# A change to a kernel

A Trainium2 kernel in raw Bass. Each change is traced through the code before it is run; then its result is given, and at the end why.

## The inputs

From the reference program:

~~~python
D_MODEL = 1024
BATCH = 1
SEQ = 128
DEPTH = 1
DEC_BATCH = 1
DEC_SEQ = 256
PAST_LEN = 128
GRID_W = 64
EPS = 1e-6
GLA_HEADS = 4
GLA_DK = 64
GLA_DV = 128
GLA_GATE_RANK = 16
GLA_GATE_NORM = 16.0
GLA_CHUNK = 32
GLA_KEY_W = GLA_HEADS * GLA_DK
GLA_VAL_W = GLA_HEADS * GLA_DV
MLA_HEADS = 4
Q_LORA = 256
KV_LORA = 128
NOPE_DIM = 64
ROPE_DIM = 32
V_DIM = 128
QK_DIM = NOPE_DIM + ROPE_DIM
MLA_OUT_W = MLA_HEADS * V_DIM
ROPE_THETA = 10000.0
ATTN_BLOCK = 128
MIX_W = GLA_VAL_W + MLA_OUT_W
IN_WIDTHS = (GLA_KEY_W, GLA_KEY_W, GLA_VAL_W, GLA_VAL_W, GLA_GATE_RANK, GLA_GATE_RANK, Q_LORA, KV_LORA, ROPE_DIM)
D_IN = sum(IN_WIDTHS)
N_EXPERTS = 64
TOP_K = 8
N_GROUPS = 8
TOPK_GROUPS = 4
D_EXPERT = 256
ROUTED_SCALE = 2.5
MOE_BLOCK = 128
kernel_name = 'hybrid_gla_mla_moe_diffusion_step'
~~~

The reference program's inputs, by name, type and shape:

~~~text
x_prompt: float32 [1, 128, 1024]
x_sample: float32 [1, 256, 1024]
c: float32 [1, 1024]
state_gla_fwd: float32 [1, 1, 4, 64, 128]
state_gla_bwd: float32 [1, 1, 4, 64, 128]
cache_mla_ckv: float32 [1, 1, 128, 128]
cache_mla_krope: float32 [1, 1, 128, 32]
c_ctx: float32 [1024]
w_ada: float32 [1, 1024, 6144]
b_ada: float32 [1, 6144]
g_norm1: float32 [1, 1024]
g_norm2: float32 [1, 1024]
w_in: float32 [1, 1024, 1984]
w_gk_fwd: float32 [1, 16, 256]
b_gk_fwd: float32 [1, 256]
w_gk_bwd: float32 [1, 16, 256]
b_gk_bwd: float32 [1, 256]
g_gla_out: float32 [1, 128]
g_q_lora: float32 [1, 256]
w_uq: float32 [1, 256, 384]
g_kv_lora: float32 [1, 128]
w_ukv: float32 [1, 128, 768]
g_qk_q: float32 [1, 96]
g_qk_k: float32 [1, 96]
w_out: float32 [1, 1024, 1024]
w_router: float32 [1, 1024, 64]
b_router: float32 [1, 64]
w_exp_gate: float32 [1, 64, 1024, 256]
w_exp_up: float32 [1, 64, 1024, 256]
w_exp_down: float32 [1, 64, 256, 1024]
w_sh_gate: float32 [1, 1024, 256]
w_sh_up: float32 [1, 1024, 256]
w_sh_down: float32 [1, 256, 1024]
~~~

## The kernel

This version passes the check below. Parts that the changes do not touch are left out, as marked.

~~~python
from contextlib import ExitStack
import numpy as np
import concourse.bass as bass
from concourse import mybir
F32 = mybir.dt.float32
F32R = mybir.dt.float32r
BF16 = mybir.dt.bfloat16
I32 = mybir.dt.int32
ALU = mybir.AluOpType
ACT = mybir.ActivationFunctionType
AX = mybir.AxisListType
P = 128
D = 1024
NC = D // P
NT = 3
TOK = NT * P
# ... lines 17 to 21 left out
NE, NG, TOPG, TOPK, DE = 64, 8, 4, 8, 256
# ... lines 23 to 26 left out
SLOT = 64
QTR = 32
QPU = P // QTR
PAIR = 2 * P
WIDE = 13
PINNED = (0, 1)
FREE = NE - len(PINNED)
NMAIN = NE // 2
NOVER = 56
NUNIT = NMAIN + NOVER // 2
UNITS = NUNIT + 2
NJOB = NE + NOVER
QMAIN, QOVER = NMAIN * QPU, 2 * NOVER
GCOL = 2 * QPU + 2
def shape_constants():
    i = np.arange(P)
    ident = np.eye(P, dtype=np.float32)
    before = (i[:, None] <= i[None, :]).astype(np.float32)
    after = (i[:, None] >= i[None, :]).astype(np.float32)
    strict = (i[:, None] < i[None, :]).astype(np.float32)
    half = ROPE // 4
# ... lines 48 to 56 left out
    earlier = np.broadcast_to((np.arange(NG)[None, :] < np.arange(NG)[:, None]).reshape(1, NG * NG), (P, NG * NG))
    over = np.broadcast_to(np.arange(NOVER).astype(np.float32), (P, NOVER))
    percol = np.arange(P)[:, None]
    last = 2 * NE * TOK
    key = -np.arange(NE).astype(np.float32)
    key[list(PINNED)] = -last * np.arange(1, len(PINNED) + 1)
    minus = np.broadcast_to(key, (P, NE))
    slots = np.where(np.isin(i, PINNED), SLOT + QTR, SLOT)[:, None]
    unit, quarter = np.arange(NMAIN)[:, None], np.arange(QPU)[None, :]
    wide = (unit > 0) & (unit <= WIDE)
    first = quarter < np.where(wide, 3, 2)
    ranks = np.where(first, unit - 1, FREE - unit)
    ranks[0] = np.where(first[0], FREE, FREE + 1)
    rankof = np.broadcast_to(ranks.reshape(1, -1), (P, QMAIN))
    turned = np.array([0, 2, 1, 0])[None, :]
    within = np.where(wide, turned, quarter % 2).reshape(1, -1)
    qoff = np.broadcast_to(QTR * np.concatenate([within, (np.arange(QOVER) % 2)[None]], 1), (P, QMAIN + QOVER))
    step = np.broadcast_to(SLOT * np.arange(TOK // SLOT), (P, TOK // SLOT))
    four = np.broadcast_to(4 * np.arange(NOVER // 4), (P, NOVER // 4))
# ... lines 76 to 95 stand in the diff
for _n, _w in (("g_gla_out", GDV), ("g_q_lora", QL), ("g_kv_lora", KL), ("g_qk_q", QK), ("g_qk_k", QK), ("b_router", NE)):
    RW[_n] = (_o, _w)
# ... lines 98 to 103 left out
def build(nc, A, O):
    ctx = ExitStack()
    with ctx:
        base = (nc.sbuf_base + 63) // 64 * 64
        def at(name, off, shape, dt=F32):
            return nc.alloc_sbuf_tensor_at(name, shape, dt, offset=base + int(off * KB))
        def sem(name):
            return ctx.enter_context(nc.semaphore(name))
# ... lines 112 to 160 left out
        ident, strict, ones = (keep[:, k * P:(k + 1) * P] for k in range(3))
# ... lines 162 to 172 left out
        def sm(*shape):
            n = int(np.prod(shape))
            a = small[:, small_used[0]:small_used[0] + n]
            small_used[0] += n
            if len(shape) == 2:
                a = a.rearrange("p (a b) -> p a b", b=shape[1])
            if len(shape) == 3:
                a = a.rearrange("p (a b c) -> p a b c", b=shape[1], c=shape[2])
            return a
# ... lines 182 to 205 left out
        ps = ctx.enter_context(nc.psum_tensor("ps", [P, 8, 512], F32))
# ... lines 207 to 212 left out
        S = {n: sem(n) for n in names}
# ... lines 214 to 218 left out
        xtmp = at("xtmp", 118, [P, D])
        w_router = at("w_router", 122, [P, NC, NE])
        x1 = at("x1", 46, [P, NT, D])
# ... lines 222 to 229 stand in the diff
        sh_a = [at(f"sh_a{t}", 58 + t, [P, DE]) for t in range(NT)]
        sh_aT = [at(f"sh_aT{t}", (201, 202, 123)[t], [P, 2, P]) for t in range(NT)]
        acc = at("acc", 34, [P, NT, D])
# ... lines 233 to 235 left out
        jobs = at("jobs", 9.5, [1, NJOB + 2], I32)
# ... lines 237 to 242 left out
        xs = at("xs", 62, [P, NC, PAIR])
# ... lines 244 to 247 left out
        first_pick = at("first_pick", 193, [P, NT, P], F32R)
# ... lines 249 to 255 left out
        def lc(n):
            return late[:, LCW[n][0]:LCW[n][0] + LCW[n][1]]
# ... lines 258 to 263 stand in the diff
            n = int(np.prod(shape))
            a = rt[:, rt_used[0]:rt_used[0] + n]
# ... lines 266 to 285 left out
        pcmp = rtile(NOVER // 4)
        slots = sm(4)
# ... lines 288 to 293 stand in the diff
        ss3, v3, r3, t3 = sm(NT), sm(NT), sm(NT), sm(NT)
# ... lines 295 to 302 stand in the diff
        gu_in = [sem(f"gu_in{k}") for k in range(2)]
        dn_in = [sem(f"dn_in{k}") for k in range(2)]
# ... lines 305 to 339 left out
        SPLIT = WIDE // 2 + 1
        AFTER = (5, SPLIT, 9)
# ... lines 342 to 348 left out
        def _(sp):
# ... lines 350 to 477 left out
            n_pairs = sp.value_load(jobs[0:1, NJOB:NJOB + 1], min_val=NMAIN // 2, max_val=NUNIT // 2)
# ... lines 479 to 487 left out
        def _(pe):
            def mm(out, l, r, first, last):
                return nc.tensor.matmul(out, l, r, start=first, stop=last)
# ... lines 491 to 569 left out
            first, second = range(NC // 2), range(NC // 2, NC)
# ... lines 571 to 786 left out
            def shared_up(t, cs=range(NC)):
                if cs[0] == 0:
                    pe.wait_ge(S["shgu_in"], 32)
                    pe.wait_ge(S["wo_sb"], wo_no[f"sg{t}"] - 2)
                o = wbank(f"sg{t}")
                for c in cs:
                    last = mm(o, h2T[:, c, t * P:(t + 1) * P], w_shgu[:, :, c, :], c == 0, c == NC - 1)
                if cs[-1] == NC - 1:
                    last.then_inc(S["wo_done"], 1)
# ... lines 796 to 801 left out
            def open_rest(n):
                if rest_no[n] > 3:
                    pe.wait_ge(S["rest_taken"], rest_no[n] - 3)
                return rbank(n)
            def shared_down(t):
                pe.wait_ge(S["shd_in"], 16)
                for n in range(2):
# ... lines 809 to 811 left out
                    last.then_inc(S["rest_done"], 1)
# ... lines 813 to 844 left out
            def gate_slots(first, bank=3):
                for k in range(first == 0, 2) if isinstance(first, int) else range(2):
                    for t in range(NT):
# ... lines 848 to 853 stand in the diff
            for t in range(NT):
                for b in range(t + 1):
# ... lines 856 to 863 left out
            mm(o[0:NE, NE:NE + 2], lc("minus")[0:1], ident[0:1, 0:2], False, True).then_inc(S["misc_done"], 1)
# ... lines 865 to 867 left out
            mm(o[0:1, 0:NE].rearrange("p (u j) -> p u j", j=2), lc("percol")[0:NE],
               ownm[0:NE].rearrange("e (u q) -> e u q", q=QPU)[:, :, 0::QPU - 1], True, True).then_inc(S["misc_done"], 1)
            pe.wait_ge(S["misc_sb"], freed_no["pos"])
            for n, z in (("tabP", posp), ("tabG", weight)):
                o = open_misc(n)
                if n == "tabG":
                    pe.wait_ge(S["weight_ready"], NT)
                for t in range(NT):
                    last = nc.tensor.transpose(o[0:NE, t * P:(t + 1) * P], z[:, t, :], ident)
                last.then_inc(S["misc_done"], 1)
            pe.wait_ge(S["first_pick"], 1)
# ... lines 879 to 885 stand in the diff
                o = open_misc(n)
# ... lines 887 to 892 left out
            shared_up(2, range(3, NC))
            pe.wait_ge(S["pick_ready"], 1)
# ... lines 895 to 900 stand in the diff
                mm(o[0:1, 0:NOVER], lc("percol")[0:NE], owner[0:NE], True, True)
                mm(o[0:1, NOVER:NOVER + 1], ntile[0:NE], ones[0:NE, 0:1], True, True).then_inc(S["rest_done"], 1)
                halves = owner[0:NE].unsqueeze(2).to_broadcast([NE, NOVER, 2])
# ... lines 904 to 908 left out
                last.then_inc(S["rest_done"], 1)
                o = open_rest("overK")
                for t in range(NT):
# ... lines 912 to 942 stand in the diff
            def down(p, half, wide):
                u = 2 * p + half
                pe.wait_ge(S["ast_ready"], u + 2)
# ... lines 946 to 952 left out
            def scatter(p, half, ks, rest_rows=0):
                i = 2 * p + half
                pe.wait_ge(S["place_ready"], i + 1)
                pe.wait_ge(S["yl_done"], 2 * i + 2)
# ... lines 957 to 968 stand in the diff
                                  ys[:, z, n * 512:(n + 1) * 512], z == 0, z == 1)
                    last.then_inc(S["scat_done"], 1)
            def scaled(k, unit, opens):
                n, t = last_order[k]
                h = slice(n * 512, (n + 1) * 512)
                if opens:
                    mm(ps[:, last_bank[k], :], place[:, unit, t * P:(t + 1) * P], yhigh[:, min(t, 1), h], True, False)
                    return mm(ps[:, last_bank[k], :], place[:, unit, t * P:(t + 1) * P], ylow[:, min(t, 1), h], False, False)
                return mm(ps[:, last_bank[k], :], place[:, unit, t * P:(t + 1) * P].bitcast(F32), yscaled[:, min(t, 1), h], False, True)
            pe.sem_inc(S["turned"], 1)
# ... lines 979 to 1045 stand in the diff
            final = pe.value_load(jobs[0:1, NJOB + 1:NJOB + 2], min_val=NMAIN // 2 - 1, max_val=NUNIT // 2 - 1)
            with pe.Fori(AFTER[2], final) as p:
                pair(p, False, AFTER_TILE[2])
# ... lines 1049 to 1064 stand in the diff
                down(p, 1, False)
                pe.wait_ge(S["place_ready"], 2 * p + 3)
# ... lines 1067 to 1070 left out
        def _(act):
            chain = [0]
            def own(i):
                chain[0] += 1
                i.then_inc(S["act_chain"], 1)
                act.wait_ge(S["act_chain"], chain[0])
# ... lines 1077 to 1082 left out
            def take(n, out, w=512, rowsn=P, scale=None):
                act.wait_ge(S["proj_done"], proj_no[n] + 1)
                i = pbank(n, w)[0:rowsn]
                if scale is None:
                    nc.scalar.copy(out, i).then_inc(S["proj_sb"], 1)
# ... lines 1088 to 1096 left out
            act.sem_inc(S["rn_ln"], 1)
            root(v1, t1, r1)
            for c in range(NC):
                act.wait_ge(S["xT_done"], c + 1)
                nc.scalar.copy(hT[:, c, :], ps[:, 4 + c % 4, 0:TOK]).then_inc(S["xT_sb"], 1)
            for t in range(NT):
                act.wait_ge(S["proj_done"], proj_no[f"mla{t}"] + 1)
                nc.scalar.copy(lrM[:, t], pbank(f"mla{t}")[:, 0:32].unsqueeze(1).to_broadcast([P, 4, 32])).then_inc(S["lr_sb"], 1)
                nc.scalar.copy(mla[:, t, :], pbank(f"mla{t}")[:, 32:448]).then_inc(S["proj_sb"], 1)
# ... lines 1106 to 1109 left out
            act.sem_inc(S["rn_ln"], 1)
# ... lines 1111 to 1139 left out
            act.sem_inc(S["proj_sb"], 1)
            def gla_copy(n, out):
                act.wait_ge(S["misc_done"], misc_no[n] + 1)
                nc.scalar.copy(out, mbank(n)).then_inc(S["misc_act"], 1)
            for t in (1, 2):
                if t == 2:
                    act.wait_ge(S["misc_done"], misc_no["p1T3"] + 1)
                for h in range(MH):
# ... lines 1148 to 1155 left out
                    act.sem_inc(S["proj_sb"], 1)
# ... lines 1157 to 1166 left out
            def norm2(t):
                if t == 2:
                    act.wait_ge(S["x1_half"], 1)
                    nc.scalar.activation(sq3[:, 0:512], x1[:, t, 0:512], ACT.Square, accum_out=ssa).then_inc(S["sq_half"], 1)
# ... lines 1171 to 1180 left out
            def scores_take(t):
# ... lines 1182 to 1184 left out
                act.sem_inc(S["hr_sb"], 1)
            def shared_silu(t):
# ... lines 1187 to 1189 left out
                nc.scalar.activation(sh_sil[:], wbank(f"sg{t}")[:, 0:DE], ACT.Silu).then_inc(S["sh_sil_ready"], 1)
            def shared_turned(t):
                act.wait_ge(S["hr_done"], hr_no[f"sa{t}"] + 1)
                nc.scalar.copy(sh_aT[t][:].rearrange("p f j -> p (f j)"), hbank(f"sa{t}", 2 * P)).then_inc(S["hr_sb"], 1)
# ... lines 1194 to 1202 left out
            act.wait_ge(S["h21_taken"], 1)
            act.sem_inc(S["hr_sb"], 1)
# ... lines 1205 to 1210 left out
            def silu(p, half):
                u = 2 * p + half
                act.wait_ge(S["up_done"], u + 1)
                act.wait_ge(S["gated"], u + 1)
                nc.scalar.activation(sil[:], ps[:, 0, 0:DE], ACT.Silu).then_inc(S["silu_done"], 1)
            def take_turned(p, half):
# ... lines 1217 to 1219 left out
                nc.scalar.copy(ast[:].rearrange("p f s -> p (f s)"), ps[:, 3, 0:2 * P]).then_inc(S["ast_ready"], 1)
            def high_y(p, half):
                u = 2 * p + half
                act.wait_ge(S["scat_done"], 6 * u + 6)
# ... lines 1224 to 1245 stand in the diff
                take_turned(p, 0)
# ... lines 1247 to 1255 stand in the diff
            act.wait_ge(S["tables_ready"], 1)
            n_pairs = act.value_load(jobs[0:1, NJOB:NJOB + 1], min_val=NMAIN // 2, max_val=NUNIT // 2)
            final = act.value_load(jobs[0:1, NJOB + 1:NJOB + 2], min_val=NMAIN // 2 - 1, max_val=NUNIT // 2 - 1)
            with act.Fori(SPLIT, final) as p:
                pair(p)
            with act.Fori(final, n_pairs) as p:
                for half in range(2):
                    silu(p, half)
                    take_turned(p, half)
                    if half == 0:
                        for k, (n, s) in enumerate(scale_order):
                            act.wait_ge(S["scaled_sb"], k + 1)
                            nc.scalar.copy(yhigh[:, s, n * 512:(n + 1) * 512], yscaled[:, s, n * 512:(n + 1) * 512]).then_inc(S["high_sb"], 1)
        @block.vector
        def _(dve):
            V = nc.vector
            chain = [0]
            def own(i):
                chain[0] += 1
                i.then_inc(S["dve_chain"], 1)
                dve.wait_ge(S["dve_chain"], chain[0])
# ... lines 1277 to 1302 left out
            V.memset(ps[:, 0, :], 0.0).then_inc(S["bank0_zero"], 1)
# ... lines 1304 to 1308 left out
            V.tensor_scalar(v1, ss1, 1.0 / D, EPS, ALU.mult, ALU.add).then_inc(S["rn_in"], 1)
# ... lines 1310 to 1313 left out
            for h in range(2):
                dve.wait_ge(S["ada1_used"], NC * (h + 1))
                V.tensor_copy(mod1[0:98, h], ps[0:98, 4 * h, 0:256]).then_inc(S["mod1_sb"], 1)
# ... lines 1317 to 1325 left out
                dve.sem_inc(S["mod_cols"], 1)
# ... lines 1327 to 1546 left out
                        V.tensor_tensor(h2[:, t, h], x1[:, t, h], mul2[s][:, h], ALU.mult).then_inc(S["xm_ready"], 1)
# ... lines 1548 to 1590 left out
                own(V.tensor_tensor(tie, tie, tc("earlier").unsqueeze(1).to_broadcast([P, n, NG * NG]), ALU.mult))
# ... lines 1592 to 1610 left out
            def weights(a, b):
# ... lines 1612 to 1617 left out
                V.scalar_tensor_tensor(weight[:, a:b], weight[:, a:b], SCALE_OUT,
                                       wsum[:, a:b].unsqueeze(2).to_broadcast([P, n, NE]), ALU.mult, ALU.mult).then_inc(S["weight_ready"], 1)
# ... lines 1620 to 1633 left out
            V.tensor_copy(h2T[:, 4:8, 2 * P:3 * P], hbank("h21").rearrange("p (c j) -> p c j", c=4)).then_inc(S["h21_taken"], 1)
# ... lines 1635 to 1638 left out
            def shared_act(t):
                dve.wait_ge(S["sh_sil_ready"], t + 1)
                V.tensor_tensor(sh_a[t][:], wbank(f"sg{t}")[:, DE:], sh_sil[:], ALU.mult).then_inc(S["wo_sb"], 1)
                dve.wait_ge(S["wo_sb"], wo_no[f"sg{t}"] + 1)
                dve.sem_inc(S["sh_a_ready"], 1)
# ... lines 1644 to 1650 left out
            V.tensor_scalar(ownm[0:NE], lc("rankof")[0:NE], rank[0:NE], None, ALU.is_equal).then_inc(S["ownm_ready"], 1)
# ... lines 1652 to 1655 left out
            dve.sem_inc(S["jobs_ready"], 1)
            off = lc("qoff").unsqueeze(1)
            dve.wait_ge(S["weight_ready"], NT)
# ... lines 1659 to 1667 left out
            V.tensor_tensor(first_pick[:].rearrange("p t (j s) -> p t j s", s=QTR),
                            slotrow[:, 0:P].rearrange("p (j s) -> p j s", s=QTR).unsqueeze(1).to_broadcast([P, NT, QPU, QTR]),
                            posq[:, :, 0:QPU].unsqueeze(3).to_broadcast([P, NT, QPU, QTR]), ALU.is_equal).then_inc(S["first_pick"], 1)
# ... lines 1671 to 1681 stand in the diff
            V.tensor_scalar(wide[0:NE], rank[0:NE], float(WIDE), float(QTR), ALU.is_lt, ALU.mult)
            own(V.tensor_scalar(narrow[0:NE], rank[0:NE], float(FREE - WIDE), float(QTR), ALU.is_ge, ALU.mult))
            own(V.scalar_tensor_tensor(cap[0:NE], wide[0:NE], lc("slots")[0:NE], narrow[0:NE], ALU.add, ALU.subtract))
            own(V.tensor_tensor(excess[0:NE], ncol[0:NE, 1:2], cap[0:NE], ALU.subtract))
            own(V.tensor_scalar(cmpc[0:NE], lc("step")[0:NE], excess[0:NE], None, ALU.is_lt))
# ... lines 1687 to 1699 left out
            def picks(p):
                cols_ = posq[:, :, bass.ds(p * 2 * QPU, 2 * QPU)] if not isinstance(p, int) else posq[:, :, p * 2 * QPU:(p + 1) * 2 * QPU]
                V.tensor_tensor(pick[:].rearrange("p t (j s) -> p t j s", s=QTR),
                                slotrow.rearrange("p (j s) -> p j s", s=QTR).unsqueeze(1).to_broadcast([P, NT, 2 * QPU, QTR]),
                                cols_.unsqueeze(3).to_broadcast([P, NT, 2 * QPU, QTR]), ALU.is_equal).then_inc(S["pick_ready"], 1)
# ... lines 1705 to 1713 stand in the diff
            V.tensor_tensor(pick[:, :, P:].rearrange("p t (j s) -> p t j s", s=QTR),
                            slotrow[:, P:].rearrange("p (j s) -> p j s", s=QTR).unsqueeze(1).to_broadcast([P, NT, QPU, QTR]),
# ... lines 1716 to 1726 stand in the diff
            dve.wait_ge(S["misc_sb"], freed_no["start"])
            ov = lc("over")[0:NE]
# ... lines 1729 to 1734 left out
            def take_slots(p):
                dve.wait_ge(S["next_ready"], p + 1)
                V.tensor_copy(slots, next_slots).then_inc(S["slots_done"], 1)
# ... lines 1738 to 1747 stand in the diff
                dve.wait_ge(S["turned"], u + 1)
                V.scalar_tensor_tensor(act_a[:], ps[:, 0, DE:2 * DE], gslot[:, half:half + 1], sil[:], ALU.mult, ALU.mult)\
# ... lines 1750 to 1760 stand in the diff
                for n in range(2):
                    dve.wait_ge(S["yh_done"], 2 * u + n + 1)
                    h = slice(n * 512, (n + 1) * 512)
                    V.tensor_tensor(ys[:, 1, h], ps[:, 1 + n, :], ys[:].bitcast(F32)[:, 0, h], ALU.subtract).then_inc(S["yl_done"], 1)
            def add_scattered(p, half):
                i = 2 * p + half
                for k in range(6):
                    dve.wait_ge(S["scat_done"], 6 * i + k + 1)
                    a = acc[:, k // 2, k % 2 * 512:(k % 2 + 1) * 512]
                    V.tensor_tensor(a, a, ps[:, 4 + (6 * half + k) % 4, :], ALU.add).then_inc(S["acc_done"], 1)
            picks(1)
            tokens(0, 1)
# ... lines 1773 to 1789 stand in the diff
                u = 2 * p + half
                dve.wait_ge(S["scat_done"], 6 * u + 6)
                for n in range(2):
                    dve.wait_ge(S["y_done"], 2 * u + n + 3)
                    h = slice(n * 512, (n + 1) * 512)
                    for s in (1, 0):
                        last = V.tensor_tensor(yscaled[:, s, h], ps[:, 1 + n, :], gt2[:, s, h], ALU.mult)
                        if half == 0:
                            last.then_inc(S["scaled_sb"], 1)
                    if half == 0:
                        dve.wait_ge(S["scaled_sb"], 2 * n + 2)
                        dve.sem_inc(S["yl_done"], 1)
                    else:
                        last.then_inc(S["yl_done"], 1)
                if half == 0:
                    for k, (n, s) in enumerate(scale_order):
                        h = slice(n * 512, (n + 1) * 512)
                        dve.wait_ge(S["high_sb"], k + 1)
                        V.tensor_tensor(ylow[:, s, h], yscaled[:, s, h], yhigh[:].bitcast(F32)[:, s, h], ALU.subtract).then_inc(S["low_sb"], 1)
            def residual(t):
# ... lines 1810 to 1827 stand in the diff
                pair(p)
            def take_rest(n):
                dve.wait_ge(S["rest_done"], rest_no[n] + 1)
                return rbank(n)
            def taken(i):
                i.then_inc(S["rest_taken"], 1)
            i = take_rest("overR")
            own(V.tensor_copy(jobs[0:1, NE:NJOB], i[0:1, 0:NOVER]))
            taken(V.tensor_scalar(pcmp[0:1], lc("four")[0:1], i[0:1, NOVER:NOVER + 1], None, ALU.is_lt))
            dve.wait_ge(S["rest_taken"], 1)
# ... lines 1838 to 1842 left out
            taken(V.scalar_tensor_tensor(posq[:, :, QMAIN:QMAIN + QOVER], i[:, 0:NT * QOVER].rearrange("p (t j) -> p t j", t=NT), -1.0,
                                         off[:, :, QMAIN:].to_broadcast([P, NT, QOVER]), ALU.add, ALU.subtract))
            V.memset(gmov[:, :, NUNIT:, :].bitcast(F32), 0.0)
            taken(gates(take_rest("overK"), NMAIN, NUNIT))
# ... lines 1847 to 1853 stand in the diff
            add_shared(0)
            for t in range(1, NT):
                with dve.Fori(AFTER[t - 1], AFTER[t]) as p:
                    pair(p)
                add_shared(t)
            n_pairs = dve.value_load(jobs[0:1, NJOB:NJOB + 1], min_val=NMAIN // 2, max_val=NUNIT // 2)
            final = dve.value_load(jobs[0:1, NJOB + 1:NJOB + 2], min_val=NMAIN // 2 - 1, max_val=NUNIT // 2 - 1)
            with dve.Fori(AFTER[2], final) as p:
                pair(p)
            with dve.Fori(final, n_pairs) as p:
                gated(p, 0)
# ... lines 1865 to 1871 stand in the diff
                gated(p, 1)
                residual(2)
                scaled_y(p, 1)
                dve.wait_ge(S["z_ready"], NT)
                for k, (n, t) in enumerate(last_order):
                    dve.wait_ge(S["scat_done"], 12 * p + 13 + k)
                    h = slice(n * 512, (n + 1) * 512)
                    V.tensor_tensor(x1[:, t, h], x1[:, t, h], ps[:, last_bank[k], :], ALU.add).then_inc(S["y_ready"], 1)
        @block.gpsimd
        def _(pool):
            G = nc.gpsimd
            pool.wait_ge(S["ada1_used"], 2 * NC)
            G.memset(modrow[:], 0.0).then_inc(S["modrow_zero"], 1)
# ... lines 1885 to 1894 left out
            pool.sem_inc(S["krope_ready"], 1)
            pool.wait_ge(S["qe_ready"], 1)
            G.memset(stateP[:], 0.0).then_inc(S["zero_ready"], 1)
# ... lines 1898 to 1904 left out
            for t in range(NT):
                pool.wait_ge(S["misc_sb"], freed_no[f"A{t}1"])
# ... lines 1907 to 1939 stand in the diff
          "g_norm2", "w_in", "w_uq", "w_ukv", "w_out", "w_router", "w_exp_down", "w_sh_gate",
          "w_sh_up", "w_sh_down")
def kernel(**inputs):
# ... lines 1943 to 1947 left out
    arrays = {n: a[n] for n in _WHOLE}
# ... lines 1949 to 1954 left out
                                                          "b_router")])[None]
    gates = _np.zeros((2, 2, 32, P), _np.float32)
# ... lines 1957 to 1964 stand in the diff
    arrays["c_late"] = _np.ascontiguousarray(_np.concatenate([part(n) for n in LATE], 1))
    arrays["c_trunk"] = _np.ascontiguousarray(_np.concatenate([part(n) for n in CW if n not in KEEP + LATE], 1))
# ... lines 1967 to 1973 left out
~~~

## The check

Each version is built for the chip and then run in the instruction-level simulator with its race detector on. The run must end, and the outputs must be finite and agree with the reference within bounds. A version can fail by a data race, a semaphore race, a deadlock, NaN or inf, wrong values, a read of memory that it has not written, or a refusal by the build. The simulator fills memory that was never written with NaN and refuses most reads of bytes that still belong to an earlier tile.

## Change 1, to the kernel above

~~~diff
--- before.py
+++ after.py
@@ -76,20 +76,22 @@
     token = np.broadcast_to((TOK - np.arange(TOK)).astype(np.float32), (P, TOK))
     mine = (i[:, None] // QTR == (np.arange(2 * QPU) % QPU)[None, :]).astype(np.float32)
     number = TOK - i[:, None] - P * np.arange(NT)[None, :]
+    fan = (i[:, None] % QTR == i[None, :] % QTR).astype(np.float32)
+    piece = (QPU * TOK + i // QTR)[:, None]
     return np.ascontiguousarray(np.concatenate(
         [ident, before, after, strict, c, s, slot, earlier, np.ones((P, P)), token, mine, number,
-         over, percol, minus, rankof, qoff, step, four, slots], 1).astype(np.float32))
+         over, percol, minus, rankof, qoff, step, four, slots, fan, piece], 1).astype(np.float32))
 CW = {}
 _o = 0
 for _n, _w in (("ident", P), ("before", P), ("after", P), ("strict", P), ("cos", 2 * ROPE), ("sin", 2 * ROPE),
                ("slot", PAIR), ("earlier", NG * NG), ("ones", P), ("token", TOK), ("mine", 2 * QPU), ("number", NT),
                ("over", NOVER), ("percol", 1), ("minus", NE), ("rankof", QMAIN), ("qoff", QMAIN + QOVER),
-               ("step", TOK // SLOT), ("four", NOVER // 4), ("slots", 1)):
+               ("step", TOK // SLOT), ("four", NOVER // 4), ("slots", 1), ("fan", P), ("piece", 1)):
     CW[_n] = (_o, _w)
     _o += _w
 CONST_W = _o
 KEEP = ("ident", "strict", "ones", "slot")
-LATE = ("token", "mine", "number", "over", "percol", "minus", "rankof", "qoff", "step", "four", "slots")
+LATE = ("token", "mine", "number", "over", "percol", "minus", "rankof", "qoff", "step", "four", "slots", "fan", "piece")
 KEEP_W, LATE_W = (sum(CW[_n][1] for _n in _k) for _k in (KEEP, LATE))
 RW = {}
 _o = 0
@@ -222,8 +224,8 @@
         sq3 = at("sq3", 186, [P, D])
         h2 = at("h2", 34, [P, NT, D])
         h2T = at("h2T", 62, [P, NC, TOK])
-        xg = at("xg", 10, [P, 2, D])
-        slot_row = at("slot_row", 9, [P, 2], I32)
+        xg = at("xg", 10, [P, 2, QPU, D // QPU])
+        piece_row = at("piece_row", 9, [P, 2, QPU], I32)
         w_shgu = at("w_shgu", 94, [P, 2, NC, DE])
         w_shd = at("w_shd", 174, [P, 2, D])
         sh_sil = at("sh_sil", 61, [P, DE])
@@ -258,6 +260,7 @@
         token, mine, number = lc("token"), lc("mine"), lc("number")
         gt2 = at("gt2", 18, [P, 2, D])
         h2_dram = nc.dram_tensor("h2_spill", [TOK, D], F32, kind="Internal").ap()
+        h2_pieces = h2_dram.rearrange("t (g d) -> (t g) d", g=QPU)
         mod_dram = nc.dram_tensor("mod_spill", [4, 2, D], F32, kind="Internal").ap()
         rt_used = [0]
         def rtile(*shape):
@@ -288,6 +291,7 @@
         gtok, gslot = slots[:, 0:2], slots[:, 2:4]
         next_slots = sm(4)
         gtmp = sm(2, 2 * QPU)
+        fanned = sm(2, QPU)
         maskb = rtb[:, 0:3 * NE].rearrange("p (t e) -> p t e", e=NE)
         strictb, onesb = rtb[:, 3 * NE:3 * NE + P], rtb[:, 3 * NE + P:3 * NE + 2 * P]
         slotsb, countb = rtb[:, 3 * NE + 2 * P:4 * NE + 2 * P], rtb[:, 4 * NE + 2 * P:]
@@ -295,8 +299,8 @@
         ssa, va = sm(1), sm(1)
         names2 = ("x1_in w_router_in shgu_in shd_in late_in x1_ready sq_done h2_ready "
                  "score_ready mask_ready cnt_sb ownm_ready owner_ready jobs_ready tables_ready sh_sil_ready sh_a_ready "
-                 "begun weight_ready h21_taken x1_half sq_half xm_ready h2_out row_ready row_taken xt_done next_ready rest_done rest_taken gt2_in scaled_sb high_sb low_sb z_ready y_ready y_out "
-                 "first_pick first_gates first_row pick_ready gtmp_ready xs_act xs_dve gates_done slots_done place_ready up_done silu_done gated "
+                 "begun weight_ready h21_taken x1_half sq_half xm_ready h2_out row_ready row_taken next_ready rest_done rest_taken gt2_in scaled_sb high_sb low_sb z_ready y_ready y_out "
+                 "first_pick first_gates first_row pick_ready gtmp_ready xs_ready fan_ready fan_done gates_done slots_done place_ready up_done silu_done gated "
                  "turned ast_ready y_done yh_done yl_done scat_done acc_done").split()
         S.update({n: sem(n) for n in names2})
         xg_in = [sem(f"xg_in{k}") for k in range(2)]
@@ -848,6 +852,11 @@
                         g = gmov[:, t, first + k, :] if isinstance(first, int) else gmov[:, t, bass.ds(first + k, 1), :].rearrange("p a b -> p (a b)")
                         last = mm(ps[:, bank, PAIR + k * GCOL:PAIR + (k + 1) * GCOL], pick[:, t, k * P:(k + 1) * P], g, t == 0, t == NT - 1)
                 last.then_inc(S["gates_done"], 1)
+            def fan_out(k, halves, bank=3):
+                pe.wait_ge(S["fan_ready"], k + 1)
+                a, b = halves[0] * QPU, (halves[-1] + 1) * QPU
+                o = ps[:, bank, PAIR + 2 * GCOL:PAIR + 2 * GCOL + 2 * QPU]
+                mm(o[:, a:b], lc("fan"), fanned.rearrange("p k q -> p (k q)")[:, a:b], True, True).then_inc(S["fan_done"], 1)
             pe.wait_ge(S["mask_ready"], 1)
             pe.wait_ge(S["late_in"], 16)
             o = open_misc("pos")
@@ -879,7 +888,9 @@
             for t in range(NT):
                 last = mm(ps[:, 1, PAIR:PAIR + GCOL], first_pick[:, t, :], gmov[:, t, 0, :], t == 0, t == NT - 1)
             last.then_inc(S["first_gates"], 1)
-            shared_up(2, range(3))
+            shared_up(2, range(1))
+            fan_out(0, range(1), 1)
+            shared_up(2, range(1, 3))
             shared_turn(0)
             pe.wait_ge(S["misc_sb"], freed_no["tabG"])
             for n, z in (("tabJ", poT), ("tabK", gaT)):
@@ -895,6 +906,7 @@
             pe.wait_ge(S["hr_sb"], hr_no["sa0"] + 1)
             gate_slots(0, 1)
             shared_turn(1)
+            fan_out(1, range(1, 2), 1)
             def over_tables():
                 pe.wait_ge(S["owner_ready"], 1)
                 o = open_rest("overR")
@@ -912,31 +924,24 @@
                     w = o[:, t * QOVER:(t + 1) * QOVER].rearrange("p (j h) -> p j h", h=2)
                     last = mm(w, gaT[0:NE, t, :], halves, True, True)
                 last.then_inc(S["rest_done"], 1)
-            def tokens_t(half, n, first=False):
-                bank = 2 if first and n else 4 + 2 * half + n
-                for c in range(4):
-                    last = nc.tensor.transpose(ps[:, bank, c * P:(c + 1) * P], xg[:, half, 4 * n + c::NC], ident)
-                last.then_inc(S["xt_done"], 1)
             def columns(wide):
                 return ((0, 32, 0), (32, 64, 0), (64, 96, 0 if wide else 1), (96, P, 1))
             def up(p, half, wide):
                 u = 2 * p + half
                 pe.wait_ge(gu_in[half], 32 * p + 32)
                 pe.wait_ge(S["gated"], u + 1)
+                pe.wait_ge(S["xs_ready"], u + 1)
                 for c in range(NC):
-                    if c == 0:
-                        pe.wait_ge(S["xs_act"], 2 * p + half + 1)
-                    if c == 4:
-                        pe.wait_ge(S["xs_dve"], 2 * p + half + 1)
                     for a, b, j in columns(wide):
                         last = mm(ps[a:b, 0, :], xs[:, c, half * P + a:half * P + b], raw_gu[half][j][:, c, :], c == 0, c == NC - 1)
                 last.then_inc(S["up_done"], 1)
-            def turn(p, half, more):
+            def turn(p, half, slots_of):
                 u = 2 * p + half
                 pe.wait_ge(S["gated"], u + 2)
                 pe.wait_ge(S["ast_ready"], u + 1)
-                if more:
-                    pe.wait_ge(S["next_ready"], p + 2)
+                if slots_of is not None:
+                    pe.wait_ge(S["next_ready"], slots_of + 2)
+                    pe.wait_ge(S["row_ready"], slots_of + 2)
                 for f in range(2):
                     last = nc.tensor.transpose(ps[:, 3, f * P:(f + 1) * P], act_a[:, f::2], ident)
                 last.then_inc(S["turned"], 1)
@@ -957,12 +962,7 @@
                 if rest_rows:
                     pe.wait_ge(S["rest_taken"], rest_rows)
                 for k in ks:
-                    if half or k > 3:
-                        pe.wait_ge(S["acc_done"], 6 * i + k - 3)
-                    elif k == 2:
-                        pe.wait_ge(S["xs_act"], 2 * p + 2)
-                    elif k == 3:
-                        pe.wait_ge(S["xs_dve"], 2 * p + 2)
+                    pe.wait_ge(S["acc_done"], 6 * i + k)
                     t, n = k // 2, k % 2
                     for z in range(2):
                         last = mm(ps[:, 4 + (6 * half + k) % 4, :], place[:, 1 - half, t * P:(t + 1) * P],
@@ -979,67 +979,55 @@
             pe.sem_inc(S["y_done"], 2)
             pe.sem_inc(S["scat_done"], 6)
             pe.wait_ge(S["wo_sb"], wo_no["sg1"] + 1)
-            pe.wait_ge(xg_in[0], 16)
-            for n in range(2):
-                tokens_t(0, n, True)
             pe.wait_ge(S["hr_sb"], hr_no["sa1"] + 1)
             up(0, 0, False)
             pe.wait_ge(S["next_ready"], 1)
             shared_turn(2)
-            turn(0, 0, False)
+            turn(0, 0, None)
             pe.wait_ge(S["misc_sb"], freed_all)
-            pe.wait_ge(xg_in[1], 16)
-            for n in range(2):
-                tokens_t(1, n)
             pe.wait_ge(S["pick_ready"], 2)
             pe.wait_ge(S["ast_ready"], 2)
             gate_slots(2)
             pe.wait_ge(S["hr_sb"], len(hr))
             down(0, 0, False)
+            fan_out(2, range(2))
             up(0, 1, True)
             scatter(0, 1, range(3))
-            turn(0, 1, True)
+            turn(0, 1, 0)
             scatter(0, 1, range(3, 6))
-            for half in range(2):
-                pe.wait_ge(xg_in[half], 32)
-                for n in range(2):
-                    pe.wait_ge(S["acc_done"], 9 + 2 * half + n)
-                    tokens_t(half, n)
+            pe.wait_ge(S["pick_ready"], 3)
+            pe.wait_ge(S["ast_ready"], 3)
+            gate_slots(4)
             down(0, 1, True)
             def pair(p, wide, rest_rows=0):
-                pe.wait_ge(S["pick_ready"], p + 2)
-                pe.wait_ge(S["ast_ready"], 2 * p + 1)
-                gate_slots(2 * p + 2)
+                fan_out(p + 2, range(2))
                 up(p, 0, wide)
                 scatter(p, 0, range(3), rest_rows)
-                turn(p, 0, True)
+                turn(p, 0, p)
                 scatter(p, 0, range(3, 6))
                 down(p, 0, wide)
                 up(p, 1, wide)
                 scatter(p, 1, range(3))
-                turn(p, 1, False)
+                turn(p, 1, None)
                 scatter(p, 1, range(3, 6))
-                for half in range(2):
-                    pe.wait_ge(xg_in[half], 16 * p + 32)
-                    for n in range(2):
-                        pe.wait_ge(S["acc_done"], 12 * p + 9 + 2 * half + n)
-                        tokens_t(half, n)
+                pe.wait_ge(S["pick_ready"], p + 3)
+                pe.wait_ge(S["ast_ready"], 2 * p + 3)
+                gate_slots(2 * p + 4)
                 down(p, 1, wide)
-            def tokens_copied(p):
-                pe.wait_ge(S["xs_act"], 2 * p + 2)
-                pe.wait_ge(S["xs_dve"], 2 * p + 2)
+            def scatters_added(p):
+                pe.wait_ge(S["acc_done"], 12 * p + 3)
             with pe.Fori(1, AFTER[0]) as p:
                 pair(p, True)
-            tokens_copied(AFTER[0])
+            scatters_added(AFTER[0])
             over_tables()
             shared_down(0)
             with pe.Fori(AFTER[0], AFTER[1]) as p:
                 pair(p, True, AFTER_TILE[0])
-            tokens_copied(AFTER[1])
+            scatters_added(AFTER[1])
             shared_down(1)
             with pe.Fori(AFTER[1], AFTER[2]) as p:
                 pair(p, False, AFTER_TILE[1])
-            tokens_copied(AFTER[2])
+            scatters_added(AFTER[2])
             shared_down(2)
             pe.wait_ge(S["tables_ready"], 1)
             n_pairs = pe.value_load(jobs[0:1, NJOB:NJOB + 1], min_val=NMAIN // 2, max_val=NUNIT // 2)
@@ -1049,16 +1037,16 @@
             with pe.Fori(final, n_pairs) as p:
                 up(p, 0, False)
                 scatter(p, 0, range(3))
-                turn(p, 0, False)
+                turn(p, 0, None)
                 scatter(p, 0, range(3, 6))
                 down(p, 0, False)
                 up(p, 1, False)
                 pe.wait_ge(S["place_ready"], 2 * p + 2)
                 pe.wait_ge(S["low_sb"], 4)
-                pe.wait_ge(S["acc_done"], 12 * p + 6)
+                pe.wait_ge(S["acc_done"], 12 * p + 9)
                 for k in range(4):
                     scaled(k, 0, True).then_inc(S["scat_done"], 1)
-                turn(p, 1, False)
+                turn(p, 1, None)
                 scaled(4, 0, True).then_inc(S["scat_done"], 1)
                 pe.wait_ge(S["ast_ready"], 2 * p + 3)
                 scaled(5, 0, True).then_inc(S["scat_done"], 1)
@@ -1224,22 +1212,13 @@
                 for n in range(2):
                     act.wait_ge(S["y_done"], 2 * u + n + 3)
                     nc.scalar.copy(ys[:, 0, n * 512:(n + 1) * 512], ps[:, 1 + n, :]).then_inc(S["yh_done"], 1)
-            def tokens(p, half):
-                act.wait_ge(S["xt_done"], 4 * p + 2 * half + 1)
-                nc.scalar.copy(xs[:, 0:4, half * P:(half + 1) * P], ps[:, 4 + 2 * half, :].rearrange("p (c s) -> p c s", c=4))\
-                    .then_inc(S["xs_act"], 1)
             act.sem_inc(S["ast_ready"], 1)
-            tokens(0, 0)
             silu(0, 0)
             shared_turned(2)
             take_turned(0, 0)
-            tokens(0, 1)
             high_y(0, 0)
             silu(0, 1)
             take_turned(0, 1)
-            act.wait_ge(S["up_done"], 2)
-            tokens(1, 0)
-            tokens(1, 1)
             high_y(0, 1)
             def pair(p):
                 silu(p, 0)
@@ -1247,9 +1226,6 @@
                 high_y(p, 0)
                 silu(p, 1)
                 take_turned(p, 1)
-                act.wait_ge(S["up_done"], 2 * p + 2)
-                tokens(p + 1, 0)
-                tokens(p + 1, 1)
                 high_y(p, 1)
             with act.Fori(1, SPLIT) as p:
                 pair(p)
@@ -1671,11 +1647,18 @@
             i = take("tabP")
             freed(V.tensor_copy(poT[0:NE].rearrange("p t j -> p (t j)"), i[0:NE, 0:TOK]))
             dve.wait_ge(S["first_gates"], 1)
+            def piece_rows(k, halves, s, bank=3):
+                dve.wait_ge(S["fan_done"], k + 1)
+                a, b = halves[0], halves[-1] + 1
+                o = ps[:, bank, PAIR + 2 * GCOL:PAIR + 2 * GCOL + 2 * QPU].rearrange("p (k q) -> p k q", k=2)
+                V.tensor_scalar(piece_row[:, a:b], o[:, a:b], -float(QPU), lc("piece"), ALU.mult, ALU.add).then_inc(S[s], 1)
             o = ps[:, 1, PAIR:PAIR + GCOL]
-            V.tensor_scalar(slot_row[:, 0:1], o[:, 2 * QPU:2 * QPU + 1], -1.0, float(TOK), ALU.mult, ALU.add).then_inc(S["first_row"], 1)
+            V.tensor_scalar(fanned[:, 0], mine[:, 0:QPU], o[:, 2 * QPU:2 * QPU + 1], None, ALU.mult)
             V.tensor_copy(next_slots[:, 0:1], o[:, 2 * QPU:2 * QPU + 1])
-            own(V.tensor_tensor(gtmp[:, 0, :], o[:, 0:2 * QPU], mine, ALU.mult))
+            V.tensor_tensor(gtmp[:, 0, :], o[:, 0:2 * QPU], mine, ALU.mult).then_inc(S["fan_ready"], 1)
+            dve.wait_ge(S["fan_ready"], 1)
             V.tensor_reduce(next_slots[:, 2:3], gtmp[:, 0, :], AX.X, ALU.add)
+            piece_rows(0, range(1), "first_row", 1)
             i = take("tabG")
             freed(V.tensor_copy(gaT[0:NE].rearrange("p t j -> p (t j)"), i[0:NE, 0:TOK]))
             shared_act(0)
@@ -1705,9 +1688,10 @@
             def gate_slots(p, bank=3):
                 dve.wait_ge(S["gates_done"], p + 1)
                 o = ps[:, bank, PAIR:PAIR + 2 * GCOL].rearrange("p (k g) -> p k g", k=2)
-                V.tensor_scalar(slot_row[:].unsqueeze(2), o[:, :, 2 * QPU:2 * QPU + 1], -1.0, float(TOK), ALU.mult, ALU.add).then_inc(S["row_ready"], 1)
+                V.tensor_tensor(gtmp, o[:, :, 0:2 * QPU], mine.unsqueeze(1).to_broadcast([P, 2, 2 * QPU]), ALU.mult).then_inc(S["gtmp_ready"], 1)
                 V.tensor_copy(next_slots[:, 0:2].unsqueeze(2), o[:, :, 2 * QPU:2 * QPU + 1])
-                V.tensor_tensor(gtmp, o[:, :, 0:2 * QPU], mine.unsqueeze(1).to_broadcast([P, 2, 2 * QPU]), ALU.mult).then_inc(S["gtmp_ready"], 1)
+                V.tensor_tensor(fanned, mine[:, 0:QPU].unsqueeze(1).to_broadcast([P, 2, QPU]),
+                                o[:, :, 2 * QPU:2 * QPU + 1].to_broadcast([P, 2, QPU]), ALU.mult).then_inc(S["fan_ready"], 1)
                 dve.wait_ge(S["gtmp_ready"], p + 1)
                 V.tensor_reduce(next_slots[:, 2:4], gtmp, AX.X, ALU.add).then_inc(S["next_ready"], 1)
             dve.wait_ge(S["misc_sb"], freed_no["tabK"])
@@ -1716,11 +1700,12 @@
                             posq[:, :, QPU:2 * QPU].unsqueeze(3).to_broadcast([P, NT, QPU, QTR]), ALU.is_equal).then_inc(S["pick_ready"], 1)
             dve.wait_ge(S["gates_done"], 1)
             o = ps[:, 1, PAIR + GCOL:PAIR + 2 * GCOL]
-            V.tensor_scalar(slot_row[:, 1:2], o[:, 2 * QPU:2 * QPU + 1], -1.0, float(TOK), ALU.mult, ALU.add).then_inc(S["row_ready"], 1)
             V.tensor_copy(next_slots[:, 1:2], o[:, 2 * QPU:2 * QPU + 1])
             V.tensor_tensor(gtmp[:, 1, :], o[:, 0:2 * QPU], mine, ALU.mult).then_inc(S["gtmp_ready"], 1)
+            V.tensor_scalar(fanned[:, 1], mine[:, 0:QPU], o[:, 2 * QPU:2 * QPU + 1], None, ALU.mult).then_inc(S["fan_ready"], 1)
             dve.wait_ge(S["gtmp_ready"], 1)
             V.tensor_reduce(next_slots[:, 3:4], gtmp[:, 1, :], AX.X, ALU.add).then_inc(S["next_ready"], 1)
+            piece_rows(1, range(1, 2), "row_ready", 1)
             shared_act(2)
             i = take("start")
             freed(V.tensor_copy(base[0:NE], i[0:NE, 0:1]))
@@ -1738,10 +1723,12 @@
                 dve.wait_ge(S["slots_done"], p + 1)
             def places(k):
                 V.tensor_scalar(place[:, k, :], token, gtok[:, k:k + 1], None, ALU.is_equal).then_inc(S["place_ready"], 1)
-            def tokens(p, half, bank=None):
-                dve.wait_ge(S["xt_done"], 4 * p + 2 * half + 2)
-                V.tensor_copy(xs[:, 4:8, half * P:(half + 1) * P], ps[:, bank or 5 + 2 * half, :].rearrange("p (c s) -> p c s", c=4))\
-                    .then_inc(S["xs_dve"], 1)
+            def tokens(p, half):
+                dve.wait_ge(xg_in[half], 16 * QPU * (p + 1))
+                if not isinstance(p, int) or p:
+                    dve.wait_ge(S["up_done"], 2 * p - 1 + half)
+                V.transpose(xs[:, :, half * P:(half + 1) * P].rearrange("p c (q s) -> p q c s", s=QTR),
+                            xg[:, half].rearrange("p q (c j) -> p q c j", j=QTR)).then_inc(S["xs_ready"], 1)
             def gated(p, half):
                 u = 2 * p + half
                 dve.wait_ge(S["silu_done"], u + 1)
@@ -1750,11 +1737,11 @@
                     .then_inc(S["gated"], 1)
             dve.sem_inc(S["gated"], 1)
             take_slots(0)
-            tokens(0, 0, 2)
+            tokens(0, 0)
             dve.sem_inc(S["place_ready"], 1)
             places(0)
             dve.sem_inc(S["yl_done"], 2)
-            dve.sem_inc(S["acc_done"], 6)
+            dve.sem_inc(S["acc_done"], 9)
             gated(0, 0)
             def low_y(p, half):
                 u = 2 * p + half
@@ -1773,17 +1760,18 @@
             gate_slots(1)
             picks(2)
             places(1)
+            piece_rows(2, range(2), "row_ready")
             low_y(0, 0)
+            tokens(1, 0)
             gated(0, 1)
             dve.wait_ge(S["hr_sb"], len(hr))
             dve.wait_ge(S["h2_out"], 16 * NT)
             for k in range(6):
                 dve.wait_ge(S["scat_done"], 6 + k + 1)
                 V.tensor_copy(acc[:, k // 2, k % 2 * 512:(k % 2 + 1) * 512], ps[:, 4 + (6 + k) % 4, :]).then_inc(S["acc_done"], 1)
-            dve.wait_ge(S["up_done"], 2)
-            tokens(1, 0)
             tokens(1, 1)
             take_slots(1)
+            gate_slots(2)
             places(0)
             low_y(0, 1)
             def scaled_y(p, half):
@@ -1810,18 +1798,18 @@
                 own(V.tensor_tensor(acc[:, t], acc[:, t], gt2[:, min(t, 1)], ALU.mult))
                 V.tensor_tensor(x1[:, t], x1[:, t], acc[:, t], ALU.add).then_inc(S["z_ready"], 1)
             def pair(p):
-                gate_slots(p + 1)
+                piece_rows(p + 2, range(2), "row_ready")
                 picks(p + 2)
                 gated(p, 0)
                 add_scattered(p, 0)
                 places(1)
                 low_y(p, 0)
+                tokens(p + 1, 0)
                 gated(p, 1)
                 add_scattered(p, 1)
-                dve.wait_ge(S["up_done"], 2 * p + 2)
-                tokens(p + 1, 0)
                 tokens(p + 1, 1)
                 take_slots(p + 1)
+                gate_slots(p + 2)
                 places(0)
                 low_y(p, 1)
             with dve.Fori(1, AFTER[0]) as p:
@@ -1847,7 +1835,7 @@
             dve.wait_ge(S["rest_taken"], 3)
             dve.sem_inc(S["tables_ready"], 1)
             def add_shared(t):
-                dve.wait_ge(S["acc_done"], 12 * AFTER[t])
+                dve.wait_ge(S["acc_done"], 12 * AFTER[t] + 3)
                 for n in range(2):
                     a = acc[:, t, n * 512:(n + 1) * 512]
                     taken(V.tensor_tensor(a, a, take_rest(f"sd{t}{n}"), ALU.add))
@@ -1865,7 +1853,7 @@
                 add_scattered(p, 0)
                 places(1)
                 dve.wait_ge(S["gt2_in"], 32)
-                dve.wait_ge(S["acc_done"], 12 * p + 6)
+                dve.wait_ge(S["acc_done"], 12 * p + 9)
                 residual(0)
                 scaled_y(p, 0)
                 residual(1)
@@ -1907,33 +1895,32 @@
                 G.tensor_tensor(attn[:, :, :, 0], attn[:, :, :, 0], attn[:, :, :, 1], ALU.add).then_inc(S["attn_ready"], 1)
             pool.wait_ge(S["g2_act"], 1)
             gain(2)
+            def fetch(half):
+                for q in range(QPU):
+                    G.indirect_dma_start(xg[:, half, q], None, h2_pieces, bass.IndirectOffsetOnAxis(ap=piece_row[:, half, q:q + 1], axis=0),
+                                         bounds_check=QPU * TOK - 1, oob_is_err=False).then_inc(xg_in[half], 16)
             def gather(p):
+                pool.wait_ge(S["xs_ready"], 2 * p)
                 pool.wait_ge(S["row_ready"], p + 1)
                 pool.sem_inc(S["row_taken"], 1)
                 for half in range(2):
-                    G.indirect_dma_start(xg[:, half], None, h2_dram, bass.IndirectOffsetOnAxis(ap=slot_row[:, half:half + 1], axis=0),
-                                         bounds_check=TOK - 1, oob_is_err=False)\
-                        .then_inc(xg_in[half], 16)
+                    fetch(half)
             pool.wait_ge(S["h2_ready"], 1)
             G.memset(xg[:], 0.0).then_inc(S["pool_chain"], 1)
             pool.wait_ge(S["pool_chain"], NT + 5)
             pool.wait_ge(S["h2_out"], 16 * NT)
             pool.wait_ge(S["first_row"], 1)
-            G.indirect_dma_start(xg[:, 0], None, h2_dram, bass.IndirectOffsetOnAxis(ap=slot_row[:, 0:1], axis=0),
-                                 bounds_check=TOK - 1, oob_is_err=False).then_inc(xg_in[0], 16)
+            fetch(0)
             pool.sem_inc(S["begun"], 1)
             pool.wait_ge(S["row_ready"], 1)
             pool.sem_inc(S["row_taken"], 1)
-            G.indirect_dma_start(xg[:, 1], None, h2_dram, bass.IndirectOffsetOnAxis(ap=slot_row[:, 1:2], axis=0),
-                                 bounds_check=TOK - 1, oob_is_err=False).then_inc(xg_in[1], 16)
-            with pool.Fori(0, SPLIT) as p:
-                pool.wait_ge(S["xt_done"], 4 * p + 4)
-                gather(p + 1)
+            fetch(1)
+            with pool.Fori(1, SPLIT) as p:
+                gather(p)
             pool.wait_ge(S["tables_ready"], 1)
-            final = pool.value_load(jobs[0:1, NJOB + 1:NJOB + 2], min_val=NMAIN // 2 - 1, max_val=NUNIT // 2 - 1)
-            with pool.Fori(SPLIT, final) as p:
-                pool.wait_ge(S["xt_done"], 4 * p + 4)
-                gather(p + 1)
+            n_pairs = pool.value_load(jobs[0:1, NJOB:NJOB + 1], min_val=NMAIN // 2, max_val=NUNIT // 2)
+            with pool.Fori(SPLIT, n_pairs) as p:
+                gather(p)
 _OUTS = [("y_prompt", (1, P, D)), ("y_sample", (1, 2 * P, D)), ("new_fwd", (1, 1, GH, GDK, GDV)),
          ("new_bwd", (1, 1, GH, GDK, GDV)), ("new_ckv", (1, 1, P, KL)), ("new_krope", (1, 1, P, ROPE))]
 _WHOLE = ("x_prompt", "x_sample", "state_gla_fwd", "state_gla_bwd", "cache_mla_ckv", "cache_mla_krope", "w_ada", "b_ada",
@@ -1957,8 +1944,8 @@
     gates[0, :, 0:16] = a["w_gk_fwd"][0].reshape(16, 2, P).transpose(1, 0, 2)
     gates[1, :, 16:32] = a["w_gk_bwd"][0].reshape(16, 2, P).transpose(1, 0, 2)
     arrays["c_wgk"] = gates.reshape(P, P)
-    halves = [a[n][0].reshape(NE, P, NC, 1, DE) for n in ("w_exp_gate", "w_exp_up")]
-    arrays["c_gate_up"] = _np.concatenate(halves, 3).reshape(NE, P, 2 * NC * DE)
+    halves = [a[n][0].reshape(NE, QPU, NC, QTR, DE).transpose(0, 1, 3, 2, 4)[:, :, :, :, None] for n in ("w_exp_gate", "w_exp_up")]
+    arrays["c_gate_up"] = _np.concatenate(halves, 4).reshape(NE, P, 2 * NC * DE)
     const = shape_constants()
     part = lambda n: const[:, CW[n][0]:CW[n][0] + CW[n][1]]
     arrays["c_keep"] = _np.ascontiguousarray(_np.concatenate([part(n) for n in KEEP], 1))
~~~

### Trace

1. The hunks, in order.
- Constants: `fan` (128 columns) and `piece` (1) join LATE.
- `xg` becomes [P,2,4,256] (still 8 KiB); `slot_row` becomes `piece_row` [P,2,4] I32 at 9 KiB.
- `h2_pieces` views the spill as 1536 rows of 256; `fanned` takes 8 small floats.
- Semaphores: `xt_done xs_act xs_dve` out, `xs_ready fan_ready fan_done` in.
- PE: `fan_out` into bank 1 or 3, columns 276 to 283; `tokens_t` removed; `gate_slots` moves to the end of a pair; scatter waits change.
- ACT: `tokens` removed.
- DVE: `piece_rows`, a transposing `tokens`, reordered pair, `acc_done` seeded with 9.
- Pool: four gathers per half, new loop bounds.
- Host: gate/up rows permuted.

2. Does the index arithmetic agree? `fan` is 1 where k%32 = m%32, and `fanned[k,q]` is the slot value where k//32 = q. The matmul gives m the value of slot 32q + m%32, namely 384 − token. `piece_rows` forms 1536 + m//32 − 4(384 − token) = 4·token + m//32, the correct quarter of that token. An empty slot gives 1536 + m//32, above `QPU * TOK - 1`, so the row is skipped over bytes that the memset of `xg` or an earlier gather wrote. Values up to 1539 are exact in fp32.

3. Do tokens and weights meet on the same feature? `xg[32a+s, q, 32c+j]` holds feature 256a+32c+j of slot 32q+s. The Trainium skill's VectorE page says that the vector transpose works in independent 32×32 blocks, so `xs[32a+j, c, 32q+s]` gets that feature. The host reshape (4, 8, 32) with transpose (0,1,3,2,4) puts feature 256a+32c+j at partition 32a+j, chunk c. Concatenation on axis 4 keeps gate and up inside each chunk. They match. Operands are fp32 in SBUF; both patterns have three free dimensions. The skill does not state an fp32 limit.

4. Startup: can PE and DVE wait on each other? DVE reads bank 1 three times and increments `fan_ready` on the last read; PE's `fan_out(0)` follows `shared_up(2, range(1))`. That wait, `wo_no["sg2"] - 2`, equals `wo_no["sg0"]` if the three are consecutive, so it does not need `shared_act(0)`, which DVE issues after `piece_rows(0)`. `fan_out(1)` sits behind `shared_turn(1)`; `shared_act(1)` must lie in the omitted lines between `shared_act(0)` and `shared_act(2)`, before this DVE wait. No cycle is visible.

5. Does a start flag in bank 1 break the open `sg2` group? `sg2` fills a whole bank. In the old code it began directly after the bank 1 gates that DVE still had to read, with no wait on that read. Those bytes could not be shared, so `sg2` is in another bank.

6. Numbers for the gate chain. `gates_done`: 1, 2 (`gate_slots(2)`), 3 (`gate_slots(4)`), then p+3 per pair; DVE's `gate_slots(p+2)` waits p+3. `fan_ready`: 1, 2, then `gate_slots(p)` gives p+2; `fan_out(p+2)` waits p+3, supplied by `gate_slots(p+1)`. For p=1 that is 4, from `gate_slots(2)`. `piece_rows(p+2)` waits `fan_done` p+3 and leaves `row_ready` at p+2. `pick_ready` p+3 comes from `picks(p+2)`. All agree.

7. Bank 3 collisions? The PSUM page makes any two engines on one bank and quadrant an error.
- `gate_slots(2p+4)` waits `ast_ready` 2p+3: ACT's last turned read is over.
- `fan_out` waits for `fanned`, the last gate read on DVE.
- `turn(p,0,p)` waits `row_ready` p+2, set by `piece_rows`.
- In the final pair, `turn(p,0,None)` waits `gated` 2p+2, behind `gate_slots(final+1)` on in-order DVE.
Each pair of accesses has an increment between them.

8. Buffer reuse. `tokens(p+1,0)` waits `up_done` 2p+1 and half 1 waits 2p+2, so `xs` is free. `xs` at 62 KiB overlaps `h2T`, which `shared_up(2)` reads; `tokens(0,0)` follows `shared_act(2)`, which needs the completed `sg2` through ACT's silu. Pool's `gather(p)` waits `xs_ready` 2p, that is `tokens(p-1,1)`, so `xg` is free. `piece_row` is rewritten by `piece_rows(p+2)` only after both `tokens(p,*)` saw all gathers land. `fanned` is rewritten after a `fan_done` wait.

9. Four DMAs share `xg_in[half]`. Each increments by 16; the wait is 64(p+1), the full total, and the next gather cannot start before it is consumed. The DMA page's warning about early engine increments therefore does not bite.

10. Scatter banks 4 to 7. Group g uses bank 4+g%4 and must follow the addition of g−4. With seed 9, adding g leaves `acc_done` at g+4; the wait is g. For g=6 to 9 the seed suffices, with `freed_all` and `len(hr)` waited earlier. g=10 needs 10, the first copy. `scatters_added(5)` asks 63, where group 59 leaves it. The final 12p+9 matches group 12p+5.

11. First and last pairs for deadlock. DVE `piece_rows(2)` waits for `fan_out(2)`, behind `down(0,0)`; PE needs `picks(1)` and `gate_slots(1)`, both earlier on DVE. `tokens(1,0)` then needs `gather(1)`: `xs_ready` 2 and `row_ready` 2 exist. PE's `turn(0,1,0)` needs `gated` 3, and `gated(0,1)` needs `up(0,1)` only. Pool runs gathers 1 to 6, then 7 to n_pairs−1; DVE's last `tokens(final)` is n_pairs−1. `tables_ready` comes after pair 4, before gather 7 is required. PE's largest gate index is 2·28+5 = 61, inside UNITS = 62.

12. Space. LATE was 905 columns and becomes 1034, or 4136 bytes, just over 4 KiB. The placement of `late`, and the width of `small` that must hold 8 more floats, are left out; no overlap can be shown from the printed lines. `piece_row` needs 32 bytes before `jobs` at 9.5 KiB. Semaphores change three for three.

13. Forecast. No fault follows from the printed code. The riskiest new access is DVE's read of the fan columns in bank 3 against the next PE transpose; `pe.wait_ge(S["row_ready"], slots_of + 2)` closes it. Remaining doubt lies in the unseen offset of `late` and in the builder's handling of the four-dimensional transpose. A pass is expected.

Verdict before the run: it passes the check (chance of passing: 70 in 100).

### Result

The version passed the check. It also gave the right result on a Trainium2 chip.

## Why change 1 passed

A near version failed with a data race:

~~~text
PsumBankConflict: PSUM bank conflict (core 0): PE WRITE(ps) and the earlier DVE READ(ps) both use PSUM bank 1, partitions 0-31, and nothing orders them: the earlier instruction is DVE instruction #379 and engine PE is only synchronized with DVE instructions through #377.
Prior Instruction I-4208 : DVE TensorTensor out=[dt.float32@small_50_set+398:[[600, 128], [1, 8]]] in=[dt.float32@ps_set+768:[[4096, 128], [1, 8]], dt.float32@late_130_set+384:[[1034, 128], [1, 8]]] op=AluOpType.mult  update:S[dve_chain]++1
[cut]
~~~

From that version to this one:

~~~diff
--- before.py
+++ after.py
@@ -1654,7 +1654,8 @@
                 V.tensor_scalar(piece_row[:, a:b], o[:, a:b], -float(QPU), lc("piece"), ALU.mult, ALU.add).then_inc(S[s], 1)
             o = ps[:, 1, PAIR:PAIR + GCOL]
-            V.tensor_scalar(fanned[:, 0], mine[:, 0:QPU], o[:, 2 * QPU:2 * QPU + 1], None, ALU.mult).then_inc(S["fan_ready"], 1)
+            V.tensor_scalar(fanned[:, 0], mine[:, 0:QPU], o[:, 2 * QPU:2 * QPU + 1], None, ALU.mult)
             V.tensor_copy(next_slots[:, 0:1], o[:, 2 * QPU:2 * QPU + 1])
-            own(V.tensor_tensor(gtmp[:, 0, :], o[:, 0:2 * QPU], mine, ALU.mult))
+            V.tensor_tensor(gtmp[:, 0, :], o[:, 0:2 * QPU], mine, ALU.mult).then_inc(S["fan_ready"], 1)
+            dve.wait_ge(S["fan_ready"], 1)
             V.tensor_reduce(next_slots[:, 2:3], gtmp[:, 0, :], AX.X, ALU.add)
             piece_rows(0, range(1), "first_row", 1)
@@ -1688,8 +1689,8 @@
                 dve.wait_ge(S["gates_done"], p + 1)
                 o = ps[:, bank, PAIR:PAIR + 2 * GCOL].rearrange("p (k g) -> p k g", k=2)
+                V.tensor_tensor(gtmp, o[:, :, 0:2 * QPU], mine.unsqueeze(1).to_broadcast([P, 2, 2 * QPU]), ALU.mult).then_inc(S["gtmp_ready"], 1)
+                V.tensor_copy(next_slots[:, 0:2].unsqueeze(2), o[:, :, 2 * QPU:2 * QPU + 1])
                 V.tensor_tensor(fanned, mine[:, 0:QPU].unsqueeze(1).to_broadcast([P, 2, QPU]),
                                 o[:, :, 2 * QPU:2 * QPU + 1].to_broadcast([P, 2, QPU]), ALU.mult).then_inc(S["fan_ready"], 1)
-                V.tensor_copy(next_slots[:, 0:2].unsqueeze(2), o[:, :, 2 * QPU:2 * QPU + 1])
-                V.tensor_tensor(gtmp, o[:, :, 0:2 * QPU], mine.unsqueeze(1).to_broadcast([P, 2, 2 * QPU]), ALU.mult).then_inc(S["gtmp_ready"], 1)
                 dve.wait_ge(S["gtmp_ready"], p + 1)
                 V.tensor_reduce(next_slots[:, 2:4], gtmp, AX.X, ALU.add).then_inc(S["next_ready"], 1)
@@ -1700,7 +1701,7 @@
             dve.wait_ge(S["gates_done"], 1)
             o = ps[:, 1, PAIR + GCOL:PAIR + 2 * GCOL]
-            V.tensor_scalar(fanned[:, 1], mine[:, 0:QPU], o[:, 2 * QPU:2 * QPU + 1], None, ALU.mult).then_inc(S["fan_ready"], 1)
             V.tensor_copy(next_slots[:, 1:2], o[:, 2 * QPU:2 * QPU + 1])
             V.tensor_tensor(gtmp[:, 1, :], o[:, 0:2 * QPU], mine, ALU.mult).then_inc(S["gtmp_ready"], 1)
+            V.tensor_scalar(fanned[:, 1], mine[:, 0:QPU], o[:, 2 * QPU:2 * QPU + 1], None, ALU.mult).then_inc(S["fan_ready"], 1)
             dve.wait_ge(S["gtmp_ready"], 1)
             V.tensor_reduce(next_slots[:, 3:4], gtmp[:, 1, :], AX.X, ALU.add).then_inc(S["next_ready"], 1)
~~~

The easiest place to break was PSUM bank 1 at start-up. DVE reads the gate columns there three times: into `fanned`, `next_slots` and `gtmp`. PE then writes the same bank in `fan_out(0, range(1), 1)` after only `pe.wait_ge(S["fan_ready"], k + 1)`. That one increment must therefore cover the last DVE read of the bank, for example by standing on it. In this version it does: `V.tensor_tensor(gtmp[:, 0, :], o[:, 0:2 * QPU], mine, ALU.mult).then_inc(S["fan_ready"], 1)`.

The near version put the increment on the first read, the `fanned` write. The message says that PE is synchronized with DVE only through #377 and names the `gtmp` multiply, #379, as unordered; the copy to `next_slots` lies between. Its `update:S[dve_chain]++1` matches the removed `own(...)`.

The other two gate reads had the same early increment. Both now carry `fan_ready` on the last bank read; they are likely the same fault, but the run stopped at the first (not run). The rule, from the PSUM skill page and the message, is that two engines must not touch one bank and quadrant at once, even at different columns. The later `dve.wait_ge(S["fan_ready"], 1)` also orders the `gtmp` write before its reduction.

The trace in hindsight. Step 4 decided it: "increments `fan_ready` on the last read", which is the line the near version lacked; step 7 says the same for bank 3. Step 9 is right: four gathers of one half are in flight on one semaphore, and what makes it safe is waiting for the full 64(p+1), with the next four held by `pool.wait_ge(S["xs_ready"], 2 * p)` until DVE has consumed that total. Step 11's "`gated(0,1)` needs `up(0,1)` only" is too narrow: `gated` also waits `turned`, which `turn(0, 0, None)` supplies; that stands earlier on PE, so the step's conclusion holds. Step 4's `wo_no` order and `shared_act(1)`, step 5's bank for `sg2`, and step 12's offsets rested on left-out lines. The pass settles the doubts about `late` and about the four-dimensional transpose being accepted.

To carry over. When a change lets PE write a PSUM bank after one DVE increment, check that the increment covers the last DVE read of that bank, other columns included: for example, that it stands on that read or on a later DVE compute instruction.
